# A change to a kernel

A Trainium2 kernel in raw Bass. Each change is traced through the code before it is run; then its result is given, and at the end why.

## The inputs

From the reference program:

~~~python
D_MODEL = 1024
BATCH = 1
SEQ = 256
DEPTH = 2
N_GROUPS = 4
GROUP_W = D_MODEL // N_GROUPS
EPS = 1e-6
MLSTM_HEADS = 4
MLSTM_DH = GROUP_W // MLSTM_HEADS
MLSTM_CONV = 4
MLSTM_CHUNK = 64
MLA_HEADS = 4
MLA_NOPE = 64
MLA_ROPE = 32
MLA_V = GROUP_W // MLA_HEADS
MLA_Q_RANK = 192
MLA_KV_RANK = 128
ROPE_BASE = 10000.0
Q_BLOCK = 128
GLA_HEADS = 4
GLA_DK = GROUP_W // (2 * GLA_HEADS)
GLA_DV = GROUP_W // GLA_HEADS
GLA_GATE_RANK = 16
GLA_TAU = 16.0
GLA_CHUNK = 64
CONV_CH = GROUP_W
CONV_WIDTH = 31
D_FF = 256 * ((8 * D_MODEL // 3 + 255) // 256)
N_EXPERTS = 8
TOP_K = 2
MOE_BLOCK = 256
N_DENSE = (DEPTH + 1) // 2
N_MOE = DEPTH // 2
IN_SPLITS = (
    2 * MLSTM_HEADS * MLSTM_DH,
    MLSTM_HEADS * MLSTM_DH,
    MLSTM_HEADS * MLSTM_DH,
    2 * MLSTM_HEADS,
    MLA_Q_RANK,
    MLA_KV_RANK,
    MLA_ROPE,
    GLA_HEADS * GLA_DK,
    GLA_HEADS * GLA_DK,
    GLA_HEADS * GLA_DV,
    GLA_HEADS * GLA_DV,
    GLA_GATE_RANK,
    2 * CONV_CH,
)
~~~

The reference program's inputs, by name, type and shape:

~~~text
x: float32 [1, 256, 1024]
positions: int32 [1, 256]
norm1_g: float32 [2, 1024]
w_in: float32 [2, 1024, 2680]
mlstm_conv_w: float32 [2, 4, 512]
mlstm_conv_b: float32 [2, 512]
mlstm_gate_b: float32 [2, 8]
mla_q_norm_g: float32 [2, 192]
mla_w_uq: float32 [2, 192, 384]
mla_kv_norm_g: float32 [2, 128]
mla_w_ukv: float32 [2, 128, 512]
gla_w_alpha: float32 [2, 16, 128]
gla_b_alpha: float32 [2, 128]
conv_w: float32 [2, 31, 256]
conv_b: float32 [2, 256]
conv_ln_g: float32 [2, 256]
conv_ln_b: float32 [2, 256]
fuse_g: float32 [2, 1024]
w_out: float32 [2, 1024, 1024]
norm2_g: float32 [2, 1024]
ffn_w_gate: float32 [1, 1024, 2816]
ffn_w_up: float32 [1, 1024, 2816]
ffn_w_down: float32 [1, 2816, 1024]
moe_router: float32 [1, 1024, 8]
moe_w_gate: float32 [1, 8, 1024, 2816]
moe_w_up: float32 [1, 8, 1024, 2816]
moe_w_down: float32 [1, 8, 2816, 1024]
final_norm_g: float32 [1024]
~~~

## The kernel

This version passes the check below. Parts that the changes do not touch are left out, as marked.

~~~python
import math
from contextlib import ExitStack
import numpy as np
import concourse.bass as bass
from concourse import mybir
F32 = mybir.dt.float32
F32R = mybir.dt.float32r
I32 = mybir.dt.int32
U32 = mybir.dt.uint32
ALU = mybir.AluOpType
ACT = mybir.ActivationFunctionType
AX_X = mybir.AxisListType.X
LN_EXP = "natural_log_exp_and_others"
P = 128
EPS = 1e-6
NEG = -1e30
PIECE = 2048
RING = 11
SPLIT = 3
# ... lines 20 to 54 left out
            order += [("d0", c - 1), ("d1", c - 1)]
    return order + [("d0", LAST)]
# ... lines 57 to 67 stand in the diff
SEGS = 11
SEG = 256
# ... lines 70 to 74 left out
    return 2 if j in HALF_JOBS else 3
def banks_of(j):
# ... lines 77 to 88 stand in the diff
    return early + LANDED * len(range(v, g_end, DEEP))
def product_end(c):
# ... lines 91 to 96 left out
    def done(self, ins):
        self.n += 1
        ins.then_inc(self.sem, 1)
    def wait(self, lag=0):
        if self.n > lag:
            self.eng.wait_ge(self.sem, self.n - lag)
def build(nc, x, positions, norm1_g, w_in, mlstm_conv_w, mlstm_conv_b, mlstm_gate_b,
# ... lines 104 to 107 left out
    DEPTH, D, _ = w_in.shape
    S = x.shape[1]
    TT = S // P
    KD = D // P
    HEADS = 4
# ... lines 113 to 122 left out
    assert N_FFN % RING == 0 and N_FFN % SPLIT == 0
    ctx = ExitStack()
    def sb(name, shape, dt=F32, where=ctx):
        return where.enter_context(nc.sbuf_tensor(name, shape, dt))
# ... lines 127 to 166 stand in the diff
        h = sb("h", [P, TT, D])
        ident = sb("ident", [P, P])
# ... lines 169 to 172 left out
        with ExitStack() as part:
# ... lines 174 to 190 left out
        before = sb("before", [P, P])
        cols = sb("cols", [P, 3, P])
        gate_b = sb("gate_b", [P, DEPTH, 8])
        with ExitStack() as part:
            ln_gb = sb("ln_gb", [P, 2, 256], F32, part)
        with ExitStack() as part:
            sel = sb("sel", [P, TT, P], F32, part)
# ... lines 198 to 203 stand in the diff
        ang = sb("ang", [P, 2, TT, 16])
        turn = sb("turn", [P, 2, TT, 16])
# ... lines 206 to 236 left out
        with ExitStack() as part:
            un = sb("un", [P, TT, D], F32, part)
            probs = un[:, :, :].rearrange("p t d -> p (t d)")
        with ExitStack() as part:
# ... lines 241 to 243 left out
            gx = sb("gx", [P, S], F32, part)
# ... lines 245 to 255 stand in the diff
            gsig = y[:, 0, 0:2 * S].rearrange("p (c n) -> p c n", c=2)
# ... lines 257 to 261 left out
            zl = sb("zl", [P, TT, 376], F32, part)
# ... lines 263 to 277 left out
        with ExitStack() as part:
# ... lines 279 to 283 left out
            zeros = sb("zeros", [P, D], F32, part)
        with ExitStack() as part:
            scaled = sb("scaled", [P, 512], F32, part)
            sb("pad_scaled", [P, 512], F32, part)
            fin_g = sb("fin_g", [P, D], F32, part)
            raw_slots = sb("raw_slots", [P, 2, PIECE], F32, part)
            norm_sq = sb("norm_sq", [P, D], F32, part)
# ... lines 291 to 296 stand in the diff
        uTl = sb("uTl", [P, KD, S], F32R)
        with ExitStack() as part:
# ... lines 299 to 320 left out
        with ExitStack() as part:
            low_raw = sb("low_raw", [P, SPLIT, PIECE], F32, part)
# ... lines 323 to 326 left out
        xrows_q = xrows[:, :].rearrange("p (j d) -> p j d", j=4)
# ... lines 328 to 333 left out
        bank = [ctx.enter_context(nc.psum_tensor(f"bank{i}", [P, 512], F32)) for i in range(8)]
# ... lines 335 to 360 left out
        for name in (
# ... lines 362 to 366 left out
                "grs_ready", "gv_ready", "masks_ready", "qconv_ready", "kconv_ready", "qk_sig", "qk_ready", "conv_done",
# ... lines 368 to 370 left out
                "gla_exp", "gla_qk", "x_ready", "s_ready", "dt_ready", "pt_ready", "num_ready",
                "y_m", "qT_tr", "kT_tr", "qT_ready", "kT_ready", "sc_ready", "smax_ready", "p_ready",
                "p_tr", "pT_ready", "pv_ready", "y_a", "ga_ready", "gs_ready", "go_ready",
# ... lines 374 to 380 stand in the diff
                "scat_ready", "added", "scaled_ready", "row_ready", "rows_written", "places_ready", "back_in", "out_ready", "end_moved",
                "act_chain", "dve_chain", "pool_chain"):
            sems[name] = ctx.enter_context(nc.semaphore(name))
        loaded = [ctx.enter_context(nc.semaphore(f"loaded{i}")) for i in range(N_LOADED)]
# ... lines 385 to 391 stand in the diff
        def col(i):
            return cols[:, i // P, i % P:i % P + 1]
# ... lines 394 to 399 stand in the diff
            return s["norm_tr"], steps_before(3 * l + 1) + 4
# ... lines 401 to 431 left out
        def banks_before(j):
            return CHUNKS + before_of(j, banks_of) if isinstance(j, int) else 3 * j + (CHUNKS + before_of(N_JOBS, banks_of) - 3 * N_JOBS)
        def ends_before(j):
            if isinstance(j, int):
# ... lines 436 to 438 left out
            return before_of(j, lambda m: 2 if m in HALF_JOBS else 3)
# ... lines 440 to 447 stand in the diff
                return [(0, 512, 2, P)] if b < 4 else [(0, P, 0, 64)]
# ... lines 449 to 455 left out
        def _(sp):
            def load(n, dst_src):
                if BEFORE_OF[n] is not None:
                    sp.wait_ge(s["low_ready"], BEFORE_OF[n] + 1)
                assert len(dst_src) == 2
                for dst, src in dst_src:
                    sp.dma_start(dst, src).then_inc(loaded[SLOT_OF[n]], 16)
# ... lines 463 to 482 left out
            def load_ffn(n0, l, wg, wu, wd):
                for i, (kind, c) in enumerate(FFN_ORDER):
                    n = n0 + i
                    if i == EARLY:
                        sp.wait_ge(*mixers_done(l))
# ... lines 488 to 503 left out
            for t in range(TT):
                sp.dma_start(h[:, t, :], x[0, t * P:(t + 1) * P, :]).then_inc(s[f"x{t}_in"], 16)
            for p in range(N_IN):
                if p == 4:
                    sp.wait_ge(s["rows_in"], 16 * 11)
# ... lines 509 to 516 left out
            def expert(e, j):
# ... lines 518 to 520 left out
                for p, (kind, i) in enumerate(MOE_ORDER):
                    g = N_FFN * j + p
                    if not isinstance(j, int):
                        if p >= RING:
                            sp.wait_ge(s["piece_used"], used_of(j, p - RING))
# ... lines 526 to 540 stand in the diff
                    else:
                        src = (wu if kind == "u" else wg)[:, 0, PIECE * i:PIECE * i + PIECE]
                    if isinstance(j, int) and g == N_JOBS * N_FFN - 1:
                        sp.dma_start(dst[:, 0:D], src[:, 0:D]).then_inc(moe_loaded[place_of(j, p)], 16)
                        sp.dma_start(dst[:, D:2 * D], src[:, D:2 * D]).then_inc(s["end_moved"], 16)
                    else:
                        sp.dma_start(dst, src).then_inc(moe_loaded[place_of(j, p)], 16)
# ... lines 548 to 550 left out
            sp.dma_start(fin_g[:, :], bc(final_norm_g.rearrange("(a d) -> a d", a=1), [P, D])).then_inc(s["fin_in"], 16)
            sp.wait_ge(s["jobs_ready"], 1)
            for j in range(1, E):
                expert(expert_of(j), j)
            sp.wait_ge(s["jobs_ready"], 2)
            n_over = sp.value_load(jobs_i[0:1, OVER:OVER + 1], min_val=0, max_val=OVER)
            with sp.If(n_over > 0):
                with sp.Fori(E, n_over + E) as j:
                    sp.wait_ge(s["piece_used"], used_of(j - 1, N_FFN - 1))
                    expert(sp.value_load(jobs_i[0:1, bass.ds(j - E, 1)], min_val=0, max_val=E - 1), j)
            sp.wait_ge(s["out_ready"], 2)
            sp.dma_start(out[0, 0:P, :], h[:, 0, :]).then_inc(s["end_moved"], 16)
            sp.wait_ge(s["out_ready"], 3)
            sp.dma_start(out[0, P:2 * P, 512:D], h[:, 1, 512:D]).then_inc(s["end_moved"], 16)
            sp.wait_ge(s["end_moved"], 16 * 4)
        @block.gpsimd
        def _(pool):
# ... lines 568 to 597 left out
            rows = lambda i, n: stage[i:i + n, 0, :]
# ... lines 599 to 611 left out
            for l in range(DEPTH):
                pool.dma_start(gate_b[:, l, :], bc(mlstm_gate_b[l:l + 1, :], [P, 8])).then_inc(s["gateb_in"], 16)
# ... lines 614 to 643 left out
            for l in range(DEPTH):
# ... lines 645 to 678 left out
                    angles()
                split_low("a")
# ... lines 681 to 686 stand in the diff
                    pool.dma_start(ln_gb[:, i, :], bc(src[l:l + 1, :], [P, 256])).then_inc(s["ln_in"], 16)
                pool.wait_ge(s["gla_cum"], l + 1)
                split_low("mk")
                pool.wait_ge(s["mcum_ready"], 2 * l + 1)
                pool.tensor_tensor(cumf[:, :], mrun[:, :], cumf[:, :], ALU.add).then_inc(s["mcum_ready"], 1)
# ... lines 692 to 699 left out
                for i, op in ((0, ALU.subtract), (1, ALU.add)):
                    out_ = slice(64 + 16 * i, 80 + 16 * i)
                    pool.tensor_tensor(qtok[:, :, :, out_], rt[:, 2 * i, :, 0:4, :], rt[:, 2 * i + 1, :, 0:4, :], op)
                    last = pool.tensor_tensor(ktok[:, :, :, out_], bc(rt[:, 2 * i, :, 4:5, :], [P, TT, HEADS, 16]),
                                              bc(rt[:, 2 * i + 1, :, 4:5, :], [P, TT, HEADS, 16]), op)
                last.then_inc(s["rot_ready"], 1)
                split_low("gqk")
                split_low("rg0")
# ... lines 708 to 717 stand in the diff
                for i, part in enumerate((q[:, 0:P], q[:, P:S], k[:, 0:P], k[:, 0:P], k[:, P:S])):
                    last = pool.tensor_tensor(gE[:, i, :], gE[:, i, :], part, ALU.mult)
                last.then_inc(s["gla_qk"], 1)
                pool.wait_ge(s["qk_sig"], l + 1)
                pool.tensor_tensor(qkc[:, :, :], qkc[:, :, :], qksg[:, :, :], ALU.mult).then_inc(s["qk_ready"], 1)
# ... lines 723 to 730 left out
                pool.wait_ge(s["y_c"], l + 1)
# ... lines 732 to 735 left out
                if l == 0:
                    pool.wait_ge(*mixers_done(0))
                    chain.done(pool.memset(zeros[:, :], 0.0))
                    chain.wait()
# ... lines 740 to 768 stand in the diff
                pool.dma_start(by_row[t, :, :, :], turned).then_inc(s["rows_written"], 16)
# ... lines 770 to 809 left out
            def gather_rows(n):
                if n > 1:
                    pool.wait_ge(s["xT_tr"], n - 1)
                else:
                    pool.wait_ge(s["first_T"], 2)
# ... lines 815 to 833 left out
            for i in range(2 * TT):
                if i == 0:
                    pool.wait_ge(s["rows_written"], TABLED + 16 * scatters_before(E - 1))
                    pool.wait_ge(s["xT_tr"], E - 1)
                else:
                    pool.wait_ge(s["h_ready"], 12 + i)
                pool.dma_start(back[:, :], by_tile[i // 2, :, i % 2, :]).then_inc(s["back_in"], 16)
        @block.scalar
        def _(act):
            chain = Chain(act, s["act_chain"])
            def split_high(n, width=PIECE):
                act.wait_ge(loaded[SLOT_OF[n]], 32 * FILL_OF[n])
                if n >= SPLIT:
                    act.wait_ge(s["piece_used"], n - SPLIT + 1)
                act.activation(high[:, n % SPLIT, 0:width], slot(n)[:, 0:width], ACT.Copy).then_inc(s["high_ready"], 1)
            def tile_rstd(t, k=None, squares=un, halves=False):
                if halves:
                    for i in range(2):
                        act.wait_ge(s["h_ready"], 4 * k + 2 * t + i + 1)
# ... lines 853 to 857 left out
                else:
                    if k is not None:
                        act.wait_ge(s["h_ready"], 4 * k + 2 * t + 2)
# ... lines 861 to 870 left out
            def tile_gains(k, first, t, banks, steps=range(4)):
                for g in steps:
                    act.wait_ge(s["norm_tr"], steps_before(k) + 4 * t + g + 1)
                    for i in range(2):
                        kd = 2 * g + i
# ... lines 876 to 878 left out
            def gains_of(k, first, at, g, b):
                act.wait_ge(s["norm_tr"], steps_before(k) + at + 1)
                for i in range(2):
                    kd = 2 * g + i
                    last = act.activation(uTh[:, kd, :], bank[b][:, i * S:(i + 1) * S], ACT.Copy, scale=col(first + kd))
                last.then_inc(s["uth_ready"], 1)
            def normalize_group(l, at):
                g = FUSE_ORDER[at]
# ... lines 887 to 893 stand in the diff
                chain.wait()
# ... lines 895 to 923 left out
            for l in range(DEPTH):
# ... lines 925 to 931 left out
                if l:
# ... lines 933 to 940 left out
                    act.wait_ge(s["piece_used"], n - SPLIT + 1)
                    act.activation(high[:, n % SPLIT, 0:PIECE // 2], slot(n)[:, 0:PIECE // 2], ACT.Copy).then_inc(s["b_half"], 1)
                    tile_gains(3 * l, NORM1 + KD * l, 1, START_BANKS[l])
                    act.activation(high[:, n % SPLIT, PIECE // 2:], slot(n)[:, PIECE // 2:], ACT.Copy).then_inc(s["high_ready"], 1)
# ... lines 945 to 968 left out
                act.activation(zl[:, 0, :], bank[PAIR_BANKS["l"][0]][:, 0:376], ACT.Copy).then_inc(s["zl_ready"], 1)
                used("l1")
                act.activation(zl[:, 1, :], bank[PAIR_BANKS["l"][1]][:, 0:376], ACT.Copy).then_inc(s["zl_ready"], 1)
# ... lines 972 to 1032 left out
                act.activation(gE[:, 3:5, :].rearrange("p a n -> p (a n)"), b16[:, :], ACT.Exp,
                               bias=gref[:, 1, 1:2], scale=-1.0 / 16).then_inc(s["gla_exp"], 1)
                for i in range(2):
                    act.wait_ge(s["qT_tr"], 2 * l + i + 1)
# ... lines 1037 to 1046 left out
                act.activation(negm[0:4, :], mrun[:, :], ACT.Copy, scale=-1.0).then_inc(s["negm_ready"], 1)
                act.wait_ge(s["mcol_tr"], l + 1)
                act.activation(mcol[:, 0:8], bank[4][:, 0:8], ACT.Copy)
                act.activation(mcol[:, 8:16], bank[4][:, 8:16], ACT.Exp, scale=-1.0).then_inc(s["mcol_ready"], 1)
                split_in("rg1")
                def decay(hd):
# ... lines 1053 to 1055 left out
                    act.activation(dec[:, hd, 256:384], xb[:, 256:384], ACT.Exp,
                                   bias=mcol[:, 4 + hd:5 + hd]).then_inc(s["dt_ready"], 1)
# ... lines 1058 to 1075 left out
                def probs_out(i):
                    act.wait_ge(s["p_tr"], 3 * l + i + 1)
# ... lines 1078 to 1085 left out
                act.activation(qksg[:, :, :], qkc[:, :, :], ACT.Sigmoid).then_inc(s["qk_sig"], 1)
# ... lines 1087 to 1101 left out
                act.activation(bst[:, :, 1], bst[:, :, 0], ACT.Exp, scale=-0.5).then_inc(s["conf_rstd"], 1)
# ... lines 1103 to 1112 left out
                act.activation(cacc[:, :, :], ctok[:, :, :], ACT.Sigmoid).then_inc(s["conf_sig"], 1)
# ... lines 1114 to 1116 left out
                act.wait_ge(s["go_ready"], l + 1)
# ... lines 1118 to 1123 left out
                act.activation(grd[:, :, :], gls[:, :, :], ACT.Exp, scale=-0.5).then_inc(s["grd_ready"], 1)
# ... lines 1125 to 1147 left out
            act.activation(ones_r[:, :], ones[:, 0:P], ACT.Copy).then_inc(s["route_consts"], 1)
# ... lines 1149 to 1155 left out
            last.then_inc(s["egap_ready"], 1)
            act.preload_act_table(ACT.Silu)
            def results(n):
# ... lines 1159 to 1162 left out
                if j in HALF_JOBS:
                    for i in range(2):
                        at = slice(i * 256, (i + 1) * 256)
                        act.activation(yrows[:, at], bank[ACC_BANKS[0]][:, at], ACT.Copy, scale=twin_w[:, j:j + 1]).then_inc(s["row_ready"], 1)
# ... lines 1167 to 1170 left out
            def silu_bank(j, b, last):
# ... lines 1172 to 1175 left out
                for lo, hi, n, rows in bank_parts(j, b):
                    done = act.activation(by_block(act_out[0:rows, 512 * b + lo:512 * b + hi], n),
                                          by_column(bank[b][0:rows, lo:hi], n), ACT.Silu)
                done.then_inc(s["silu_ready"], 1)
            def hidden_out(j, b):
                act.wait_ge(s["hid_tr"], banks_before(j) + (b + 1))
# ... lines 1182 to 1187 stand in the diff
                act.activation(wslot[:, :], weights, ACT.Copy).then_inc(s["selT_ready"], 1)
# ... lines 1189 to 1195 left out
            def half(j, kind="plain"):
                if kind == "over":
                    act.preload_act_table(ACT.Silu)
                    act.wait_ge(s["added"], 4 * j - 4 * (E - 1))
                    for t in range(TT):
                        act.dma_start(over_x[:, t, :], tokens_d.rearrange("(t p) d -> t p d", t=TT)[t, :, :]).then_inc(moe_loaded[DEEP - 2], 16)
                    act.wait_ge(s["gath_ready"], j - (E - 1))
                    for q in range(2):
# ... lines 1204 to 1210 stand in the diff
                for b in range(3):
                    silu_bank(j, b, 2)
# ... lines 1213 to 1216 left out
            def finish(n):
                act.preload_act_table_set(LN_EXP)
# ... lines 1219 to 1227 stand in the diff
                chain.done(act.activation(squares[:, t, at], h[:, t, at], ACT.Square, accum_out=ss[:, t, half:half + 1]))
                chain.wait()
                if half == 0:
                    chain.done(act.activation(ss[:, t, 0:1], ss[:, t, 0:1], ACT.Copy, scale=1.0 / D, bias=EPS))
                else:
                    chain.done(act.activation(lnv[:, t, 0:1], ss[:, t, 1:2], ACT.Ln, bias=ss[:, t, 0:1], scale=1.0 / D))
# ... lines 1234 to 1241 left out
        def _(dve):
            chain = Chain(dve, s["dve_chain"])
            def split_low(n, width=PIECE):
                dve.wait_ge(s["high_ready"], n + 1)
                to = low[:, n % SPLIT, :]
                dve.tensor_tensor(to[:, 0:width], slot(n)[:, 0:width],
                                  high[:, n % SPLIT, 0:width].bitcast(F32), ALU.subtract).then_inc(s["low_ready"], 1)
            def normalize(l, t):
                dve.wait_ge(s["rstd_ready"], 4 * l + t + 1)
                for i in range(2):
                    at = slice(i * 512, (i + 1) * 512)
                    dve.tensor_scalar(un[:, t, at], h[:, t, at], rstd[:, t, 0:1], None, ALU.mult).then_inc(s["un_ready"], 1)
            def tile_gains(k, first, t, banks, steps=range(4)):
                for g in steps:
                    dve.wait_ge(s["uth_ready"], steps_before(k) + 4 * t + g + 1)
                    for i in range(2):
                        kd = 2 * g + i
# ... lines 1259 to 1263 left out
            def gains_of(k, first, at, g, b):
                dve.wait_ge(s["uth_ready"], steps_before(k) + at + 1)
                for i in range(2):
                    kd = 2 * g + i
# ... lines 1268 to 1271 left out
            def ffn(n0, scale, start):
# ... lines 1273 to 1277 left out
                for c in range(CHUNKS):
# ... lines 1279 to 1293 left out
                    last.then_inc(s["hTl_ready"], 1)
            def add_half(t, half, b, sem, value):
                dve.wait_ge(s[sem], value)
                dst = h[:, t, half * 512:(half + 1) * 512]
                dve.tensor_tensor(dst, bank[b][:, :], dst, ALU.add).then_inc(s["h_ready"], 1)
# ... lines 1299 to 1302 left out
            for l in range(DEPTH):
# ... lines 1304 to 1328 left out
                if l:
                    dve.wait_ge(s["moe_in"], 16)
                    dve.tensor_tensor(router[:, :, :], router[:, :, :], bc(cols[:, 0, NORM2 + KD:NORM2 + 2 * KD].unsqueeze(2), [P, KD, E]),
                                      ALU.mult).then_inc(s["router_ready"], 1)
                if l == 0:
                    split_in("l1")
                if l:
# ... lines 1336 to 1339 left out
                    dve.tensor_tensor(low[:, n % SPLIT, PIECE // 2:], slot(n)[:, PIECE // 2:],
                                      high[:, n % SPLIT, PIECE // 2:].bitcast(F32), ALU.subtract).then_inc(s["low_ready"], 1)
# ... lines 1342 to 1379 left out
                dve.tensor_tensor(gb[:, :, :], zl[:, :, 0:8], bc(gate_b[:, l:l + 1, :], [P, TT, 8]), ALU.add).then_inc(s["gates_in"], 1)
# ... lines 1381 to 1473 left out
                dve.tensor_tensor(y[:, :, 768:1024], ctok[:, :, :], cacc[:, :, :], ALU.mult).then_inc(s["y_c"], 1)
# ... lines 1475 to 1523 left out
            def logits_out(t):
                dve.wait_ge(s["logit_mm"], t + 1)
                dve.tensor_copy(logitsT[:, t, :], bank[LOGITS_BANKS[t]][0:E, 0:P]).then_inc(s["lt_ready"], 1)
            def route(t):
                dve.wait_ge(s["logit_ready"], t + 1)
# ... lines 1529 to 1538 left out
                dve.tensor_tensor(routed[:, t, :], oh[:, t, 0, :], oh[:, t, 1, :], ALU.add).then_inc(s["routed_ready"], 1)
# ... lines 1540 to 1560 left out
            def route_weights():
                dve.wait_ge(s["over_ready"], 1)
                dve.wait_ge(s["egap_ready"], 1)
# ... lines 1564 to 1679 left out
            def tokens_turned(n):
                dve.wait_ge(s["tokens_in"], 16 * before_of(n + 1, chunks_of) - 16 * chunks_of(0) + SLOTTED)
# ... lines 1682 to 1689 stand in the diff
                    dve.wait_ge(s["bank_done"], ends_before(j) + (last + b + 1))
                else:
                    dve.wait_ge(s["piece_used"], used_of(j, 2 * SEGS - 1))
                for lo, hi, n, rows in bank_parts(j, b):
                    part = by_block(act_out[0:rows, 512 * b + lo:512 * b + hi], n)
                    done = dve.tensor_tensor(part, by_column(bank[b][0:rows, lo:hi], n), part, ALU.mult)
                done.then_inc(s["hid_ready"], 1)
            def finish(n):
                dve.wait_ge(s["h_ready"], 12 + 2 * TT)
                dve.wait_ge(s["selT_ready"], n - (E - 1))
                dve.wait_ge(s["piece_used"], N_FFN * n + MOE0)
                dve.tensor_scalar(yrows[64:P, 0:512], bank[ACC_BANKS[0]][64:P, :], wslot[64:P, :], None, ALU.mult).then_inc(s["yl_ready"], 1)
# ... lines 1702 to 1706 left out
            def add_back(i):
                dve.wait_ge(s["back_in"], 16 * (i + 1))
                dve.tensor_tensor(h[:, i // 2, :], back[:, :], h[:, i // 2, :], ALU.add).then_inc(s["h_ready"], 1)
# ... lines 1710 to 1716 left out
            def half(j, kind="plain"):
                if kind == "over":
                    dve.wait_ge(s["selT_tr"], j - (E - 1))
                    select(j)
# ... lines 1721 to 1727 stand in the diff
                else:
                    tokens_turned(j + 1)
# ... lines 1730 to 1736 stand in the diff
            slot_places()
            job_loads()
# ... lines 1739 to 1758 left out
        def _(pe):
# ... lines 1760 to 1782 left out
            def product(dst, terms):
                for i, ((ah, al), (bh, bl)) in enumerate(terms):
                    first, final = i == 0, i == len(terms) - 1
# ... lines 1786 to 1793 left out
            def ffn(n0, first_half, last_half):
                def products(kind, c, ts=range(TT)):
# ... lines 1796 to 1798 left out
                    for t in ts:
# ... lines 1800 to 1802 left out
                        for k in range(4):
                            kd = 4 * kh + k
# ... lines 1805 to 1811 left out
                def down(c, half_of, ts=range(TT), fs=(0, 1)):
                    n = n0 + FFN_AT[(f"d{half_of}", c)]
                    pe.wait_ge(s["hTl_ready"], c + 1)
# ... lines 1815 to 1847 left out
                for c in range(1, CHUNKS):
                    if c < LAST:
# ... lines 1850 to 1855 left out
                        pe.wait_ge(s["hTl_ready"], c)
# ... lines 1857 to 1879 left out
            for l in range(DEPTH):
# ... lines 1881 to 2094 left out
                last.then_inc(s["pv_ready"], 1)
# ... lines 2096 to 2106 left out
                pe.wait_ge(s["qk_ready"], l + 1)
# ... lines 2108 to 2122 left out
                last.then_inc(s["go_ready"], 1)
# ... lines 2124 to 2134 left out
                last.then_inc(s["num_ready"], 1)
# ... lines 2136 to 2148 left out
                    tile_transposes(2, 0, h, "h_ready", 0, SPLIT_BANKS)
                    out_half(3, 1)
                    ffn(DENSE0,
                        first_half=lambda: tile_transposes(2, 1, h, "h_ready", 0, SPLIT_BANKS),
                        last_half=lambda: tile_transposes(3, 0, un, "un_ready", 4, START_BANKS[1]))
                else:
                    def spin(n):
                        pe.wait_ge(s["route_consts"], 1)
# ... lines 2157 to 2160 left out
                    def route_transposes(t):
                        for i, b in enumerate(ROUTE_BANKS[t]):
                            pe.wait_ge(s["h_ready"], 8 + 2 * t + i + 1)
# ... lines 2164 to 2167 left out
                    def logits(t):
# ... lines 2169 to 2175 left out
                        last.then_inc(s["logit_mm"], 1)
                    def logits_transpose(t):
                        b = LOGITT_BANKS[t]
                        pe.wait_ge(s["lt_ready"], t + 1)
                        claim(b, "routed_ready", t + 1)
                        pe.transpose(bank[b][:, 0:E], logitsT[:, t, :], ident[0:E, 0:E]).then_inc(s["logit_ready"], 1)
                    pe.wait_ge(s["router_ready"], 1)
# ... lines 2183 to 2191 left out
            pe.wait_ge(s["route_consts"], 1)
            pe.wait_ge(s["routed_ready"], 1)
# ... lines 2194 to 2197 left out
            pe.wait_ge(s["routed_ready"], 2)
            pe.matmul(bank[2][:, E:2 * E], before_r[:, :], routed[:, 1, :], start=False, stop=True).then_inc(s["rank_ready"], 1)
            claim(4, "over_ready", 1)
            for t in range(TT):
# ... lines 2202 to 2215 stand in the diff
                pe.wait_ge(s["sel_ready"], n - (E - 3))
                pe.wait_ge(moe_loaded[DEEP - 2], 32 * n + (landed_before(DEEP - 2, N_JOBS * N_FFN) - 32 * (E - 1)))
                for half in range(2):
                    for t in range(TT):
                        last = pe.matmul(bank[5 + half][:, :], sel[:, t, :], over_x[:, t, half * 512:(half + 1) * 512],
                                         start=(t == 0), stop=(t == TT - 1))
                last.then_inc(s["gath_ready"], 1)
            def gathered_transposes(n):
# ... lines 2224 to 2226 left out
                last.then_inc(s["xT_tr"], 1)
            def finish(n):
# ... lines 2229 to 2231 left out
                for t, n_half in LAST_ORDER:
                    rows = slice(64 * n_half, 64 * n_half + 64)
                    o = bank[SCATTER_BANKS[2 * t + n_half]][:, :]
                    pe.matmul(o, selT[rows, t, :], yrows[rows, 0:512], start=True, stop=True).then_inc(s["scat_ready"], 1)
# ... lines 2236 to 2247 left out
            def gates(j, kind, whole):
                x, nb = x_of(j), 5 if whole else 3
                for i in range(SEGS):
# ... lines 2251 to 2253 left out
                    for f in range(8 * i, 8 * i + 8):
# ... lines 2255 to 2257 left out
                        first, final = k == 0, k == KD - 1
# ... lines 2259 to 2285 left out
            def hidden_transposes(j, b):
                pe.wait_ge(s["hid_ready"], banks_before(j) + (b + 1))
                hi, rows = bank_parts(j, b)[-1][1], bank_parts(j, b)[-1][3]
# ... lines 2289 to 2291 left out
            def down(j, i, whole, in_two=False):
# ... lines 2293 to 2295 left out
                for part in range(2):
                    first, final = i == 0 and part == 0, i == SEGS - 1 and part == 1
# ... lines 2298 to 2317 left out
            def big(j):
                if j:
                    pe.wait_ge(s["xT_tr"], j)
                else:
                    pe.wait_ge(s["x_act"], 1)
                    pe.wait_ge(s["x_dve"], 1)
# ... lines 2324 to 2333 left out
            def half(j, kind="plain"):
                if kind == "over":
# ... lines 2336 to 2339 left out
                    pe.wait_ge(s["x_act"], j - (E - 2))
                    pe.wait_ge(s["x_dve"], j - (E - 2))
                else:
                    pe.wait_ge(s["xT_tr"], j)
# ... lines 2344 to 2375 left out
~~~

## The check

Each version is built for the chip and then run in the instruction-level simulator with its race detector on. The run must end, and the outputs must be finite and agree with the reference within bounds. A version can fail by a data race, a semaphore race, a deadlock, NaN or inf, wrong values, a read of memory that it has not written, or a refusal by the build. The simulator fills memory that was never written with NaN and refuses most reads of bytes that still belong to an earlier tile.

## Change 1, to the kernel above

~~~diff
--- before.py
+++ after.py
@@ -57,11 +57,10 @@
 FFN_ORDER = ffn_pieces()
 FFN_AT = {key: n for n, key in enumerate(FFN_ORDER)}
 DENSE_SLOTS = [2, 3, 4, 5, 6, 7, 8, 9, 10, 0, 1]
-MOE_SLOTS = [4, 0, 1, 2, 3, 6, 7, 8, 9, 10, 5]
+MOE_SLOTS = [9, 10, 4, 5, 0, 8, 7, 1, 6, 2, 3]
 SLOT_OF = ([5, 6, 7, 0, 1, 2, 3, 4, 0, 1, 2, 3, 4, 0, 1] + [DENSE_SLOTS[i % RING] for i in range(N_FFN)]
            + [5, 6, 7, 2, 3, 4, 0, 1, 2, 3, 4, 0, 1, 2, 3] + [MOE_SLOTS[i % RING] for i in range(N_FFN)])
 EARLY = 3
-MOE_EARLY = 5
 FILL_OF = [SLOT_OF[:n + 1].count(v) for n, v in enumerate(SLOT_OF)]
 BEFORE_OF = [max([m for m in range(n) if SLOT_OF[m] == v], default=None) for n, v in enumerate(SLOT_OF)]
 assert len(FFN_ORDER) == N_FFN
@@ -77,12 +76,12 @@
     return 3 if j in HALF_JOBS else 5
 def before_of(j, count):
     return sum(count(m) for m in range(j))
-DEEP = 16
+DEEP = 17
 N_JOBS = 8
 EARLY_LOADS = ("x0_in", "x1_in", "norm1_in")
 N_LOADED = DEEP - len(EARLY_LOADS)
 OVER_TOTAL = LANDED * (N_FFN // RING)
-RING_PLACE = [0, 1, 2, 3, 4, 5, 6, 7, 8, 9, 14, 15, 11, 12, 13, 10]
+RING_PLACE = [0, 1, 2, 16, 3, 4, 5, 6, 7, 8, 9, 14, 15, 10, 11, 12, 13]
 def landed_before(v, g_end):
     at = RING_PLACE[v]
     early = 32 * SLOT_OF[:-N_FFN].count(MOE_SLOTS[at]) if at < RING else 16 if at >= N_LOADED else 0
@@ -127,40 +126,31 @@
     with ctx:
         with ExitStack() as part:
             sb("ring_0_to_4", [P, 5, PIECE], F32, part)
-            ckvT = sb("ckvT", [P, S], F32, part)
-            cqT = sb("cqT", [P, 2, S], F32, part)
-            ctok = cqT[:, :, :]
-            with ExitStack() as rows:
-                moe_g = sb("moe_g", [P, D], F32, rows)
-            qtok = sb("qtok", [P, TT, 4, 96], F32, part)
-            ktok = sb("ktok", [P, TT, 4, 96], F32, part)
-            rin = sb("rin", [P, TT, 5, 32], F32, part)
-            rt = sb("rt", [P, 4, TT, 5, 16], F32, part)
-            dec = sb("dec", [P, 4, 384], F32, part)
-            gS = sb("gS", [P, 4, 3, P], F32, part)
+            with ExitStack() as first:
+                ckvT = sb("ckvT", [P, S], F32, first)
+                rin = sb("rin", [P, TT, 5, 32], F32, first)
+                rt = sb("rt", [P, 4, TT, 5, 16], F32, first)
+            probT = sb("probT", [P, 3, 4, P], F32, part)
             vm = sb("vm", [P, TT, 256], F32, part)
-            gE = sb("gE", [P, 5, P], F32, part)
-            cumf = sb("cumf", [4, S], F32, part)
-            aj = sb("aj", [4, S], F32, part)
-            mrun = sb("mrun", [4, S], F32, part)
-            negm = sb("negm", [P, S], F32R, part)
-            qksg = sb("qksg", [P, 4, S], F32, part)
-            junk = sb("junk", [P, 256], F32, part)
-            gref = sb("gref", [P, 2, 2], F32, part)
-            smax = sb("smax", [P, TT, 4], F32, part)
-            psums = sb("psums", [P, TT, 4], F32, part)
-            mcol = sb("mcol", [P, 16], F32, part)
-            mden = sb("mden", [P, TT, 4], F32, part)
-            gss = sb("gss", [P, TT, 4], F32, part)
-            gls = sb("gls", [P, TT, 4], F32, part)
-            grd = sb("grd", [P, TT, 4], F32, part)
-            bst = sb("bst", [P, TT, 6], F32, part)
-            bag = sb("bag", [P, TT, 2], F32, part)
             with ExitStack() as scores:
                 qT = sb("qT", [96, 4, S], F32, scores)
                 kT = sb("kT", [96, 4, S], F32, scores)
-            probT = sb("probT", [P, 3, 4, P], F32, part)
+            gS = sb("gS", [P, 4, 3, P], F32, part)
             osq = sb("osq", [P, TT, 4, 64], F32, part)
+            with ExitStack() as tokens:
+                qtok = sb("qtok", [P, TT, 4, 96], F32, tokens)
+                ktok = sb("ktok", [P, TT, 4, 96], F32, tokens)
+            dec = sb("dec", [P, 4, 384], F32, part)
+            cqT = sb("cqT", [P, 2, S], F32, part)
+            ctok = cqT[:, :, :]
+            gE = sb("gE", [P, 5, P], F32, part)
+            junk = sb("junk", [P, 256], F32, part)
+            with ExitStack() as gates:
+                cumf = sb("cumf", [4, S], F32, gates)
+                aj = sb("aj", [4, S], F32, gates)
+                mrun = sb("mrun", [4, S], F32, gates)
+                negm = sb("negm", [P, S], F32R, gates)
+            qksg = sb("qksg", [P, 4, S], F32, part)
         with ExitStack() as part:
             ring_r = sb("ring_r", [P, RING, PIECE], F32R, part)
         ring = sb("ring", [P, RING, PIECE])
@@ -198,6 +188,17 @@
             selT = sb("selT", [P, TT, P], F32, part)
         ctx.enter_context(nc.sbuf_tensor("keep_ln", [P, 2, 256], F32))
         router = sb("router", [P, KD, E])
+        gains = sb("gains", [P, KD])
+        gref = sb("gref", [P, 2, 2])
+        smax = sb("smax", [P, TT, 4])
+        psums = sb("psums", [P, TT, 4])
+        mcol = sb("mcol", [P, 16])
+        mden = sb("mden", [P, TT, 4])
+        gss = sb("gss", [P, TT, 4])
+        gls = sb("gls", [P, TT, 4])
+        grd = sb("grd", [P, TT, 4])
+        bst = sb("bst", [P, TT, 6])
+        bag = sb("bag", [P, TT, 2])
         invf = sb("invf", [P, 16])
         pos_i = sb("pos_i", [P, TT], I32)
         pos_f = sb("pos_f", [P, TT])
@@ -245,11 +246,9 @@
             gmn2 = sb("gmn2", [P, S], F32, part)
             b16 = gx
         with ExitStack() as part:
-            yrows = sb("yrows", [P, D], F32, part)
-            back = sb("back", [P, D], F32, part)
-            xrows = back
+            over_x = sb("over_x", [P, TT, D], F32, part)
         with ExitStack() as part:
-            over_x = sb("over_x", [P, TT, D], F32, part)
+            un_slot = sb("un_slot", [P, PIECE], F32, part)
         keep_un = ctx.enter_context(nc.sbuf_tensor("keep_un", [P, TT, D], F32))
         with ExitStack() as part:
             y = sb("y", [P, TT, D], F32, part)
@@ -291,6 +290,10 @@
             size_f = 4 * (1024 + 1024 + 4096 + 1024 - 96)
         ctx.enter_context(nc.sbuf_tensor("keep_b", [P, max(size_b, size_f) // 4 + 96], F32))
         with ExitStack() as part:
+            with ExitStack() as rows:
+                yrows = sb("yrows", [P, D], F32, rows)
+                back = sb("back", [P, D], F32, rows)
+                xrows = back
             u32 = sb("u32", [P, KD, S], F32, part)
             spare = sb("spare", [P, KD, S], F32, part)
         uTh = sb("uTh", [P, KD, S], F32R)
@@ -374,7 +377,7 @@
                 "osq_ready", "gss_ready", "grd_ready", "y_g", "conf_tr", "bn_ready", "conf_rstd",
                 "conf_n", "conf_ln", "conf_sig", "y_c", "out_half",
                                 "silu_ready", "hid_ready", "hid_tr", "hTh_ready",
-                "hTl_ready", "logit_ready", "router_ready", "route_consts", "logit_mm", "lt_ready", "hg_ready", "first_T", "x_act", "x_dve", "egap_ready", "routed_ready",
+                "hTl_ready", "logit_ready", "router_ready", "route_consts", "logit_mm", "lt_ready", "first_T", "x_act", "x_dve", "egap_ready", "routed_ready",
                 "rank_ready", "jobs_ready", "key_copied", "u32_act", "u32_dve", "over_ready", "group_ready", "xs_ready", "tokens_in", "xT_tr", "sel_ready", "selT_tr", "wcol_ready",
                 "bank_done", "fin_in",
                 "gath_ready", "selT_ready", "yh_ready", "yl_ready",
@@ -385,7 +388,7 @@
         s = sems
         in_place = lambda parts: [parts[at] for at in RING_PLACE]
         moe_loaded = [loaded[v] for v in MOE_SLOTS] + loaded[RING:] + [s[name] for name in EARLY_LOADS]
-        moe_slots = [ring[:, v, :] for v in MOE_SLOTS] + [low_raw[:, i, :] for i in range(SPLIT)] + [raw_slots[:, i, :] for i in range(2)]
+        moe_slots = [ring[:, v, :] for v in MOE_SLOTS] + [low_raw[:, i, :] for i in range(SPLIT)] + [raw_slots[:, i, :] for i in range(2)] + [un_slot[:, :]]
         moe_loaded, moe_slots = in_place(moe_loaded), in_place(moe_slots)
         def bc(ap, shape):
             return ap.to_broadcast(shape)
@@ -394,6 +397,10 @@
         NORM2, FUSE, CONVB, MCONVB, MCONVW, GLAB, KVG, QG1, QG2 = 16, 32, 48, 52, 60, 92, 94, 96, 98
         CONVW = P
         NORM1 = 2 * P
+        SLOT_FREED = {5: (("pv_ready", DEPTH),),
+                      8: (("ga_ready", HEADS * DEPTH), ("qk_ready", DEPTH)),
+                      7: (("num_ready", DEPTH), ("y_c", DEPTH)),
+                      6: (("go_ready", DEPTH), ("y_g", DEPTH))}
         def slot(n):
             return ring[:, SLOT_OF[n], :]
         def mixers_done(l):
@@ -440,8 +447,8 @@
         def scatters_before(j):
             return before_of(j, lambda m: 1 if m in HALF_JOBS else 3)
         def x_of(j):
-            if not isinstance(j, int) or j == 0:
-                return u32[:, :, 0:P]
+            if not isinstance(j, int):
+                return spare[:, :, 0:P]
             return xT if j % 2 else spare[:, :, 0:P]
         def bank_parts(j, b):
             if isinstance(j, int) and j not in HALF_JOBS:
@@ -526,15 +533,15 @@
                     elif g >= DEEP:
                         sp.wait_ge(s["piece_used"], MOE0 + g - DEEP + 1)
                     elif RING_PLACE[g] < RING:
-                        if g == MOE_EARLY:
-                            sp.wait_ge(*mixers_done(1))
-                        elif MOE_SLOTS[RING_PLACE[g]] == 5:
-                            sp.wait_ge(s["hg_ready"], 2 * TT)
+                        for freed, count in SLOT_FREED.get(MOE_SLOTS[RING_PLACE[g]], ()):
+                            sp.wait_ge(s[freed], count)
                         sp.wait_ge(s["low_ready"], BEFORE_OF[MOE0 + RING_PLACE[g]] + 1)
                     elif RING_PLACE[g] < RING + SPLIT:
                         sp.wait_ge(s["piece_used"], MOE0 - SPLIT + RING_PLACE[g] - RING + 1)
+                    elif RING_PLACE[g] < RING + SPLIT + 2:
+                        sp.wait_ge(*mixers_done(1))
                     else:
-                        sp.wait_ge(*mixers_done(1))
+                        sp.wait_ge(s["p_tr"], 3 * DEPTH)
                     dst = moe_slot(j, p)
                     if kind == "d":
                         src = wd[256 * i:256 * i + 256, :].rearrange("(p s) n -> p (s n)", s=2)
@@ -681,6 +688,7 @@
                 split_low("mq")
                 if l == 0:
                     pool.dma_start(router[:, :, :], moe_router[0].rearrange("(k p) e -> p k e", p=P)).then_inc(s["moe_in"], 16)
+                    pool.dma_start(gains[:, :], norm2_g[DEPTH - 1].rearrange("(p k) -> p k", p=P)).then_inc(s["moe_in"], 16)
                 else:
                     pool.wait_ge(s["conf_ln"], l)
                 for i, src in enumerate((conv_ln_g, conv_ln_b)):
@@ -708,10 +716,6 @@
                 split_low("rg1")
                 split_low("vo0")
                 split_low("vo1")
-                if l:
-                    pool.wait_ge(s["qT_tr"], 4)
-                    pool.wait_ge(s["kT_tr"], 4)
-                    pool.dma_start(moe_g[:, :], bc(norm2_g[DEPTH - 1:DEPTH, :], [P, D])).then_inc(s["moe_in"], 16)
                 pool.wait_ge(s["gla_exp"], l + 1)
                 pool.wait_ge(s["gqk_ready"], l + 1)
                 q, k = gqk[:, 0, :], gqk[:, 1, :]
@@ -740,29 +744,21 @@
                     for i in range(4):
                         pool.dma_start(rows_d[i * P:(i + 1) * P, :], zeros[:, :]).then_inc(s["rows_written"], 16)
                     pool.dma_start(slots_d.rearrange("(p e) c -> p (e c)", e=E), zeros[:, :]).then_inc(s["rows_written"], 16)
-            pool.wait_ge(s["moe_in"], 32)
             pool.wait_ge(*mixers_done(1))
             for j in range(E):
                 pool.memset(job_at[:, j:j + 1], float(JOB_AT[j]))
                 last = pool.memset(job_cap[:, j:j + 1], 32.0 * chunks_of(j))
             last.then_inc(s["consts"], 1)
-            for t in range(TT):
-                for i in range(2):
-                    pool.wait_ge(s["h_ready"], 8 + 2 * t + i + 1)
-                    at = slice(i * 512, (i + 1) * 512)
-                    by_k = lambda ap: ap.rearrange("q (p k) -> q k p", k=KD)
-                    pool.tensor_tensor(un[:, t, :].rearrange("q (k p) -> q k p", k=KD)[:, :, 64 * i:64 * i + 64],
-                                       by_k(h[:, t, at]), by_k(moe_g[:, at]), ALU.mult).then_inc(s["hg_ready"], 1)
             by_row = tokens_d.rearrange("(t p) (b c) -> t p b c", t=TT, c=P)
             for t, turned in enumerate((xT, table)):
-                pool.wait_ge(s["hg_ready"], 2 * t + 2)
+                pool.wait_ge(s["h_ready"], 8 + 2 * t + 2)
                 pool.wait_ge(s["rstd_ready"], 6 + t + 1)
                 if t == 0:
                     pool.wait_ge(s["piece_used"], MOE0)
                 else:
                     pool.wait_ge(s["logit_mm"], TT)
                 quads = turned.rearrange("p (q b) (k c) -> p b q k c", b=2, c=32)
-                feats = un[:, t, :].rearrange("p (b k q c) -> p b q k c", b=2, k=4, q=4)
+                feats = h[:, t, :].rearrange("p (q c b k) -> p b q k c", q=4, c=32, b=2)
                 for b in range(2):
                     chain.done(pool.tensor_scalar(quads[:, b], feats[:, b], rstd[:, t, 0:1], None, ALU.mult))
                 chain.wait()
@@ -887,7 +883,7 @@
                 act.wait_ge(s[FUSE_DONE[at]], l + 1)
                 for t in range(TT):
                     chain.wait()
-                    chain.done(act.activation(junk[:, :], y[:, t, g * 256:(g + 1) * 256],
+                    chain.done(act.activation(zl[:, 0, 0:256], y[:, t, g * 256:(g + 1) * 256],
                                               ACT.Square, accum_out=ss[:, t, g:g + 1]))
                 chain.wait()
                 chain.done(act.activation(lnv[:, :, g:g + 1], ss[:, :, g:g + 1], ACT.Ln, bias=epst[:, :], scale=1.0 / 256))
@@ -1182,6 +1178,10 @@
                 hi, rows = bank_parts(j, b)[-1][1], bank_parts(j, b)[-1][3]
                 act.activation(hidT[:, 4 * b:4 * b + hi // P, 0:rows], bank[b][:, 0:hi // P * rows].rearrange("p (f n) -> p f n", n=rows),
                                ACT.Copy).then_inc(s["hTh_ready"], 1)
+            def x_out(x, n):
+                for k in range(4):
+                    last = act.activation(x[:, k, 0:n], bank[5][:, k * n:(k + 1) * n], ACT.Copy, scale=gains[:, k:k + 1])
+                last.then_inc(s["x_act"], 1)
             def own_slots(j, weights):
                 act.wait_ge(s["selT_tr"], j - (E - 2))
                 act.activation(selT[:, :, :], bank[OWN_BANK][:, 0:2 * P].rearrange("p (t n) -> p t n", t=TT), ACT.Copy)
@@ -1204,7 +1204,7 @@
                         last = act.activation(by_quad[:, q], bank[5][:, q * 256:(q + 1) * 256].rearrange("p (b k c) -> p b k c", b=2, k=4), ACT.Copy)
                     last.then_inc(s["xs_ready"], 1)
                     act.wait_ge(s["xT_tr"], j)
-                    act.activation(x_of(j)[:, 0:4, :], bank[5][:, :].rearrange("p (k n) -> p k n", k=4), ACT.Copy).then_inc(s["x_act"], 1)
+                    x_out(x_of(j), P)
                     own_slots(j, bank[OWN_BANK][:, 2 * P:2 * P + 1])
                 else:
                     results(j)
@@ -1219,9 +1219,10 @@
                 act.wait_ge(s["piece_used"], N_FFN * n + MOE0)
                 act.activation(yrows[0:64, 0:512], bank[ACC_BANKS[0]][0:64, :], ACT.Copy, scale=wslot[0:64, :]).then_inc(s["yh_ready"], 1)
             act.wait_ge(s["first_T"], 1)
-            act.activation(x_of(0)[:, 0:4, 0:96], bank[5][:, 0:384].rearrange("p (k n) -> p k n", k=4), ACT.Copy).then_inc(s["x_act"], 1)
+            act.wait_ge(s["moe_in"], 32)
+            x_out(x_of(0), 96)
             n_jobs = jobs(act, big, half, finish)
-            squares = u32[:, :, :].rearrange("p (t k) n -> p t (k n)", t=TT)
+            squares = spare[:, :, :].rearrange("p (t k) n -> p t (k n)", t=TT)
             for i, (t, half) in enumerate(LAST_ORDER):
                 act.wait_ge(s["added"], 4 * n_jobs - (4 * E - 1 - i))
                 at = slice(half * 512, (half + 1) * 512)
@@ -1682,8 +1683,13 @@
                 if n > 1:
                     dve.wait_ge(s["piece_used"], used_of(n - 2, 2 * SEGS - 1))
                 r = chunks_of(n)
-                dve.transpose(x_of(n)[:, :, 0:32 * r].rearrange("p k (j n) -> p j k n", j=r),
-                              xrows_q[:, 0:r, :].rearrange("p j (k n) -> p j k n", k=KD)).then_inc(s["xT_tr"], 1)
+                x = x_of(n)[:, :, 0:32 * r]
+                chain.done(dve.transpose(x.rearrange("p k (j n) -> p j k n", j=r), xrows_q[:, 0:r, :].rearrange("p j (k n) -> p j k n", k=KD)))
+                chain.wait()
+                dve.tensor_tensor(x, x, bc(gains[:, :].unsqueeze(2), [P, KD, 32 * r]), ALU.mult).then_inc(s["xT_tr"], 1)
+            def x_out(x, n):
+                dve.tensor_tensor(x[:, 4:8, 0:n], bank[6][:, 0:4 * n].rearrange("p (k n) -> p k n", k=4),
+                                  bc(gains[:, 4:8].unsqueeze(2), [P, 4, n]), ALU.mult).then_inc(s["x_dve"], 1)
             def gated(j, b, last):
                 dve.wait_ge(s["silu_ready"], banks_before(j) + (b + 1))
                 if b < last:
@@ -1721,7 +1727,7 @@
                     dve.tensor_copy(wcol[:, :], wts[:, :, column(j)].rearrange("p t a -> p (t a)")).then_inc(s["wcol_ready"], 1)
                     tokens_out(j)
                     dve.wait_ge(s["xT_tr"], j)
-                    dve.tensor_copy(x_of(j)[:, 4:8, :], bank[6][:, :].rearrange("p (k n) -> p k n", k=4)).then_inc(s["x_dve"], 1)
+                    x_out(x_of(j), P)
                 elif kind == "last":
                     for i in range(2 * TT):
                         add_back(i)
@@ -1730,7 +1736,8 @@
                 for b in range(3):
                     gated(j, b, 2)
             dve.wait_ge(s["first_T"], 2)
-            dve.tensor_copy(x_of(0)[:, 4:8, 0:96], bank[6][:, 0:384].rearrange("p (k n) -> p k n", k=4)).then_inc(s["x_dve"], 1)
+            dve.wait_ge(s["moe_in"], 32)
+            x_out(x_of(0), 96)
             route_weights()
             load_order()
             job_names()
@@ -2202,14 +2209,15 @@
                 last = pe.matmul(bank[4][:, 0:E], ones_r[:, :], routed[:, t, :], start=(t == 0), stop=(t == TT - 1))
             last.then_inc(s["rank_ready"], 1)
             spin(3)
-            pe.wait_ge(s["hg_ready"], 2 * TT)
+            pe.wait_ge(s["h_ready"], 12)
+            by_k = h[:, :, :].rearrange("q t (p k) -> q t k p", k=KD)
             pe.wait_ge(s["sel_ready"], 1)
             for i, (b, out_) in enumerate(((5, "x_act"), (6, "x_dve"))):
                 claim(b, out_, 1)
                 for k in range(4):
                     kd = 4 * i + k
                     for t in range(TT):
-                        last = pe.matmul(bank[b][:, k * 96:(k + 1) * 96], un[:, t, kd * P:(kd + 1) * P], sel[:, t, 0:96],
+                        last = pe.matmul(bank[b][:, k * 96:(k + 1) * 96], by_k[:, t, kd, :], sel[:, t, 0:96],
                                          start=(t == 0), stop=(t == TT - 1))
                 last.then_inc(s["first_T"], 1)
             def gather(n):
~~~

### Trace

1. Hunks in order.
   - `MOE_SLOTS` is permuted and `MOE_EARLY` is removed.
   - `DEEP` goes from 16 to 17, with a new `RING_PLACE`.
   - The scratch under ring slots 5 to 8 is laid out again.
   - `gains` is new, and the small tensors move out of the ring.
   - `un_slot` is added; `yrows` and `back` move onto `u32`.
   - `hg_ready` goes.
   - `SLOT_FREED` and the SP waits that use it are new. `x_of` uses `spare` for job 0 and the overflow jobs.
   - The `gains` DMA on `moe_in` is added in layer 0. The `moe_g` DMA and the Pool multiply are removed.
   - Token rows are read from `h`.
   - Square scratch becomes `zl`, and final squares go to `spare`.
   - ACT and DVE `x_out` multiply by `gains`, as does the transpose of later jobs.
   - PE reads `h` through `by_k`.

2. Ring places. 11 ring slots + 3 `low_raw` + 2 `raw_slots` + 1 `un_slot` = 17 = `DEEP`. `RING_PLACE` holds 0 to 16 once each. `N_LOADED` = 17 - 3 = 14, so the semaphores are 11 + `loaded[11..13]` + 3 early ones = 17. Places 14, 15 and 16 start from 16, which matches `16 if at >= N_LOADED`. The two lists have equal length and the same permutation.

3. Bytes under the ring. A slot is 2048*4 = 8192 bytes, and the pad covers slots 0 to 4.
   - `first` takes 1024 + 1280 + 2560 = 4864 and is released. `probT` 6144 + `vm` 2048 = 8192: slot 5.
   - `qT` + `kT` = 8192 is released. `gS` 6144 + `osq` 2048 = 8192: slot 6.
   - `qtok` + `ktok` = 6144 is released. `dec` 6144 + `cqT` 2048 = 8192: slot 7.
   - `gE` 2560 + `junk` 1024 + `qksg` 4096 = 7680: slot 8. The four released gate tensors take 4096 in its place.
   
   Slots 9 and 10 carry no scratch, and `MOE_SLOTS` begins with 9 and 10.

4. Does a slot load overtake a reader? Slot 5 waits `pv_ready` >= 2, slot 8 waits `ga_ready` >= 8 and `qk_ready` >= 2, slot 7 waits `num_ready` and `y_c`, and slot 6 waits `go_ready` and `y_g`. `qksg` has its printed reader under `qk_ready`, and `ctok` under `y_c`. The matmul that reads `vm`, the writers of `gS`, most of the writers of `dec`, and the readers of `negm` are in left-out lines, so these orders cannot be decided on paper.

5. First trips on SP. g = 0, 1, 2 have places 0, 1, 2 (slots 9, 10, 4). g = 3 has place 16 and waits `p_tr` >= 6 before writing `un_slot`, the bytes of `un` that `probs` held. g = 4 has place 3, slot 5. Could SP wait on something that needs a later load? The mixer weights are issued before the expert pieces, and the awaited counts come from those mixers. No cycle appears in the printed lines.

6. Feature order. Old: `un` at k*128 + p took `h` at 8p + k. New PE operand: `"q t (p k) -> q t k p"` with k = 8 picks h[8p + kd], the same element. Token rows: b*512 + k*128 + q*32 + c meant kd = 4b + k and p = 32q + c, hence h index 256q + 8c + 4b + k, which is exactly `(q c b k)`. `gains` from `"(p k) -> p k"` holds g[8p + k]. ACT scales kd 0 to 3, DVE kd 4 to 7, and job n > 0 all eight. Gain is applied once on every path.

7. Legality of the multiplies. DVE `x_out` takes one input from PSUM (bank 6) and one from SBUF, within the one-PSUM-input limit. ACT takes `scale=gains[:, k:k + 1]`, a [P,1] pointer. The in-place DVE multiply after the transpose has `chain.done` and `chain.wait` between, which same-engine read-after-write requires.

8. Reuse of `u32` and `spare`. `back` is upper `u32`; the gather of job 1 waits `first_T` >= 2, and PE gets there after its logits work. x_of(0) and x_of(2) share `spare`; the transpose for n = 2 waits `used_of(0, 2 * SEGS - 1)`. The last even numbered job is 6, then 7 uses `xT`, so the overflow input on `spare` follows finished reads.

9. Removed waits. The Pool lines had `h_ready` per half; the row build now waits `h_ready` >= 8 + 2t + 2, giving 10 and 12. PE waits 12 instead of `hg_ready` 4. The removed Pool `moe_in` >= 32 guarded `moe_g`; ACT and DVE now wait `moe_in` >= 32 before reading `gains`. The new readers of `gains` are covered.

10. What about the other reader of `moe_in`? The unchanged DVE code in layer 1 is `dve.wait_ge(s["moe_in"], 16)` followed by the multiply on `router[:, :, :]`. Before, the second increment came from the `moe_g` DMA, issued only in layer 1 after `qT_tr` >= 4 and `kT_tr` >= 4. Those are late layer 1 events, while the DVE wait stands near the top of its layer 1 body.

11. Now in layer 0 Pool issues `pool.dma_start(router...)...then_inc(s["moe_in"], 16)` and at once `pool.dma_start(gains...)...then_inc(s["moe_in"], 16)`, with no wait between. Both are in flight together, and the total is 32. Does queue order make the first 16 belong to `router`? The Trainium skill's page "DMA: Bandwidth & Descriptors" says the opposite: two DMAs through one engine or queue are not ordered in completion, and two in flight on one semaphore can fill a threshold between them. The `gains` transfer (4 KiB, 8 contiguous values per partition) can post part of its 16 while `router` is still landing, so each may supply part.

12. Does anything else close it? The layer 0 work lies between, so in time both have very probably landed. But no printed wait in layer 0 is on `moe_in`: Pool's following waits are `gla_cum` and others, and a later Pool compute instruction does not by itself imply a DMA landed. The only waits for 32 come after the layer 1 wait for 16. Thus the printed lines do not show the read of `router` ordered after its load. Some left-out line might wait for 32, but none printed does.

13. Elsewhere the printed code separates such cases: `load` waits whole pairs (`32 * FILL_OF[n]`), the final split piece uses `end_moved`, and `back_in` DMAs are spaced by `h_ready`. The new pair on `moe_in` lacks that separation.

14. Weighing. Indexing, gain, place counts and slot bytes hold. The mixer scratch overlays remain partly unseen and could give a data race. The likely fault is the wait for 16 on a semaphore with two unordered DMA increments, present on every schedule and met at the start of layer 1, before any MoE code. The forecast is a semaphore race.

Verdict before the run: it fails with a semaphore race (chance of passing: 24 in 100).

### Result

The version passed the check.

## Why change 1 passed

A near version failed with a data race:

~~~text
RaceCondition: Single-core race (core 0)
WRITE(u32) without proper synchronization with prior op READ(yrows) which is PE instruction #7171, but this WRITE is only synchronized with PE instructions through #7168.
Prior Instruction I-12475 :  PE Matmult out=[dt.float32@bank3_set:[[512, 128], [1, 512]]] in=[dt.float32@yrows_set+65536:[[1024, 64], [1, 512]], dt.float32@selT_set+16512:[[256, 64], [1, 128]]] start_tensor_calc=True stop_tensor_calc=True tile_size=(64, 128) tile_position=(64, 0)  update:S[scat_ready]++1
[cut]
~~~

From that version to this one:

~~~diff
--- before.py
+++ after.py
@@ -1223,5 +1223,5 @@
             x_out(x_of(0), 96)
             n_jobs = jobs(act, big, half, finish)
-            squares = u32[:, :, :].rearrange("p (t k) n -> p t (k n)", t=TT)
+            squares = spare[:, :, :].rearrange("p (t k) n -> p t (k n)", t=TT)
             for i, (t, half) in enumerate(LAST_ORDER):
                 act.wait_ge(s["added"], 4 * n_jobs - (4 * E - 1 - i))
~~~

The riskiest reuse is `u32`. `yrows` now takes its first 4096 bytes per partition and `back` the next 4096. In `finish`, PE issues four matmuls that read `yrows[rows, 0:512]`, one per `LAST_ORDER` entry. ACT then writes `squares[:, t, at]` after `act.wait_ge(s["added"], 4 * n_jobs - (4 * E - 1 - i))`. With 8 jobs and i = 0 this is `added` >= 1, which covers only the first of the four adds.

The near version kept `squares` on `u32`, where t = 0 is exactly the bytes of `yrows`. Its message shows that: the write is ordered behind PE #7168, while #7171 still reads `yrows` from partition 64. The gap of three fits first and fourth matmul; that the write is the i = 0 square is likely.

The line that holds is `squares = spare[:, :, :]...`. `spare` carries x of the even, odd and overflow jobs. Their reads precede the final scatter matmuls on PE, and matmuls complete in program order, so an add behind `scat_ready` covers them. The deciding rule, that a write must be ordered behind every earlier reader of its bytes, comes from the message.

The trace in hindsight. The change of `squares` appears in step 1 and no later step tests it. Step 8, "Reuse of `u32` and `spare`", checked `back` and the x inputs but neither the readers of `yrows` nor the final squares. Setting the wait for `added` >= 1 beside the four `yrows` matmuls would have shown the main risk and that `spare` closes it.

Steps 10 to 14 took two DMAs on `moe_in` as the probable checker failure (24 in 100 was left for a pass). The run reported no semaphore race; which ordering the checker accepted is not shown. The printed pattern is still in the passing version: both DMAs add 16, then DVE waits for 16 before reading `router`. The skill's DMA page says that two DMAs through one engine are not ordered, so the chip hazard is not excluded by the pass (not run), unless an unprinted wait closes it. Step 14's "on every schedule" overstated it: the run reported no semaphore race. Step 13 also names the wrong place: `load` only issues the pair of DMAs, and the wait for `32 * FILL_OF[n]` is in ACT's `split_high`.

To carry over. When a buffer is moved onto memory that late scratch also uses, compare that scratch's first wait count with the last reader of the moved buffer; a wait for the first of several adds does not cover the later matmuls.
